# A change to a kernel

A Trainium2 kernel in Tile for eight cores. Each change is traced through the code before it is run; then its result is given, and at the end why.

## The inputs

From the reference program:

~~~python
D_MODEL = 2048
BATCH = 1
SEQ = 256
DEPTH = 1
GRID_W = 64
MEM_LEN = 256
EPS = 1e-6
NA_HEADS = 8
NA_HEAD_DIM = 128
NA_WIDTH = NA_HEADS * NA_HEAD_DIM
NA_ROWS_MAX = 8
NA_COLS = 16
MLA_HEADS = 8
MLA_Q_RANK = 512
MLA_KV_RANK = 256
MLA_NOPE_DIM = 128
MLA_ROPE_DIM = 64
MLA_V_DIM = 128
MLA_QK_DIM = MLA_NOPE_DIM + MLA_ROPE_DIM
MLA_WIDTH = MLA_HEADS * MLA_V_DIM
ROPE_THETA = 10000.0
Q_BLOCK = 128
D_MIX = NA_WIDTH + MLA_WIDTH
IN_WIDTH = 3 * NA_WIDTH + MLA_Q_RANK + MLA_KV_RANK + MLA_ROPE_DIM
X_HEADS = 4
X_HEAD_DIM = D_MODEL // X_HEADS
D_FF = ((8 * D_MODEL + 3 * 256 - 1) // (3 * 256)) * 256
kernel_name = "hybrid_natten_mla_encoder"
_drawn_inputs = setup_float32
def setup_float32(seed: int = 0) -> dict:
    key = jax.random.key(0)
    ks = jax.random.split(key, 24)
    def dense(k, shape, fan_in):
        return jax.random.normal(k, shape, jnp.float32) * (fan_in ** -0.5)
    def gain(k, shape):
        return 1.0 + 0.02 * jax.random.normal(k, shape, jnp.float32)
    L = DEPTH
    return {
        "x": jax.random.normal(ks[0], (BATCH, SEQ, D_MODEL), jnp.float32),
        "mem": jax.random.normal(ks[1], (BATCH, MEM_LEN, D_MODEL), jnp.float32),
        "ln_mix": gain(ks[2], (L, D_MODEL)),
        "w_in": dense(ks[3], (L, D_MODEL, IN_WIDTH), D_MODEL),
        "q_norm": gain(ks[4], (L, MLA_Q_RANK)),
        "kv_norm": gain(ks[5], (L, MLA_KV_RANK)),
        "w_uq": dense(ks[6], (L, MLA_Q_RANK, MLA_HEADS * MLA_QK_DIM), MLA_Q_RANK),
        "w_ukv": dense(ks[7], (L, MLA_KV_RANK, MLA_HEADS * (MLA_NOPE_DIM + MLA_V_DIM)), MLA_KV_RANK),
        "na_rpb": 0.1 * jax.random.normal(ks[8], (L, NA_HEADS, 2 * NA_ROWS_MAX - 1, 2 * NA_COLS - 1), jnp.float32),
        "na_out_norm": gain(ks[9], (L, NA_WIDTH)),
        "mla_out_norm": gain(ks[10], (L, MLA_WIDTH)),
        "w_out": dense(ks[11], (L, D_MIX, D_MODEL), D_MIX),
        "ln_mem": gain(ks[12], (L, D_MODEL)),
        "mem_norm": gain(ks[13], (L, D_MODEL)),
        "w_xq": dense(ks[14], (L, D_MODEL, D_MODEL), D_MODEL),
        "w_xk": dense(ks[15], (L, D_MODEL, D_MODEL), D_MODEL),
        "w_xv": dense(ks[16], (L, D_MODEL, D_MODEL), D_MODEL),
        "w_xo": dense(ks[17], (L, D_MODEL, D_MODEL), D_MODEL),
        "ln_ffn": gain(ks[18], (L, D_MODEL)),
        "w_gate": dense(ks[19], (L, D_MODEL, D_FF), D_MODEL),
        "w_up": dense(ks[20], (L, D_MODEL, D_FF), D_MODEL),
        "w_down": dense(ks[21], (L, D_FF, D_MODEL), D_FF),
        "final_norm": gain(ks[22], (D_MODEL,)),
    }
def setup_float32(seed=0):
    import zlib
    import numpy as np
    out = dict(_drawn_inputs(seed))
    spreads = {}
    factors = {'q_norm': 5.442,
     'kv_norm': 3.457,
     'na_out_norm': 5.333,
     'mla_out_norm': 5.487,
     'ln_mem': 8.0,
     'mem_norm': 8.0,
     'ln_ffn': 5.115,
     'final_norm': 2.828}
    for name, (base, spread) in spreads.items():
        noise = np.random.default_rng([zlib.crc32(name.encode()), seed]).standard_normal(out[name].shape)
        drawn = base * np.exp(spread * noise) if base else spread * noise
        out[name] = __import__('jax').numpy.asarray(drawn.astype(out[name].dtype))
    for name, factor in factors.items():
        out[name] = (out[name] * factor).astype(out[name].dtype)
    return out
def setup_inputs():
    return {k: jnp.asarray(v).astype(jnp.bfloat16) for k, v in setup_float32(0).items()}
~~~

## The kernel

This version passes the check below. Parts that the changes do not touch are left out, as marked.

~~~python
import numpy as np
from concourse import mybir, bass
from concourse.libnrt import PhysicalAddress, get_dma_mask_from_physical, logical_to_physical_core_id
F16 = mybir.dt.float16
F32 = mybir.dt.float32
F32R = mybir.dt.float32r
BF = mybir.dt.bfloat16
AF = mybir.ActivationFunctionType
OP = mybir.AluOpType
AX = mybir.AxisListType
ALL = ("core_a", "core_b", "hbm")
EPS = 1e-6
def input_shard_spec():
    col = (None, None, ALL)
    return {
        "w_uq": col, "w_ukv": col, "w_out": col,
        "w_xq": col, "w_xk": col, "w_xv": col, "w_xo": col,
        "w_gate": col, "w_up": col, "w_down": (None, ALL, None),
        "na_rpb": (None, ALL, None, None),
        "na_out_norm": (None, ALL), "mla_out_norm": (None, ALL),
        "ln_mem": (None, ALL), "ln_ffn": (None, ALL),
    }
def _tables():
# ... lines 24 to 27 left out
    rope = np.concatenate([np.tile(cos, (2, 1)), np.concatenate([sin, -sin], 0)], 1)
# ... lines 29 to 36 left out
    J = np.zeros((128, 128), np.float16)
# ... lines 38 to 49 left out
def _pack(d):
    off, o = {}, 0
    for k, v in d.items():
        off[k] = (o, v.shape[1])
        o += v.shape[1]
    return np.concatenate(list(d.values()), 1), off
def kernel(tc, ins, outs):
    nc = tc.nc
    V, A, T, S, Q = nc.vector, nc.scalar, nc.tensor, nc.sync, nc.gpsimd
    rope_np, s8_np, d16 = _tables()
    b16, o16 = _pack(d16)
    t_rope = nc.inline_tensor(rope_np, name="tabrope")
    t_s8 = nc.inline_tensor(s8_np, name="tabsel8")
    t16 = nc.inline_tensor(b16, name="tab16")
    t_id = nc.inline_tensor(np.eye(128, dtype=np.float16), name="tabid")
    G = [list(range(8))]
    W = {k: v[0] for k, v in ins.items() if k != "final_norm"}
    out = outs[0][0]
    SYNC = mybir.DependencyInfo(mybir.DependencyClass.Sync, mybir.DependencyReason.DATA)
    DEPTH = 4
    ET = mybir.EngineType
    ENG = {ET.PE, ET.Activation, ET.DVE, ET.Pool, ET.SP}
    with tc.sbuf_pool(name="perm", bufs=1) as PP, tc.psum_pool(name="ps", bufs=8) as PSP:
        def psum():
            return PSP.tile([128, 512], F32, name="psb", tag="psb")
        cur = [PP]
        def sb(shape, dt, name, tag=None):
            return cur[0].tile(shape, dt, name=name, tag=tag or name)
# ... lines 78 to 91 left out
        NS = 40
        with tc.collective(replica_groups=G, shared_outs=[t[:] for t in shared], sems=NS) as cc, tc.manual_schedule(engines=ENG):
            sems = list(cc.sems)
            def xch(dst, src, kind, pat):
                sem = sems.pop(0)
                inc = cc.remote_dma_broadcast_einops(dst, src, remote_sem=sem, **{kind: pat})
                cc.wait_inc(sem, inc, acquire=[dst])
            def xch_pair(dst, src):
                sem = sems.pop(0)
                inc = None
                for arm in tc.SwitchCoreId([ET.Pool], n=512):
# ... lines 103 to 108 left out
                    inc = n
                    cc.remote_dma(dst, src, remote_sem=sem, pid=pa.pnc, routing_id=pa.rid, dma_engine_mask=mask)
                cc.wait_inc(sem, inc, acquire=[dst])
            stream, depth = [], [DEPTH]
            pend = []
            def pump(n=None, after=None):
                for _ in range(len(pend) if n is None else n):
                    wload(*pend.pop(0), after=after)
                    after = None
            def wq_k(tile, src, step):
                v = rows(src)
                for k in range(0, v.shape[1], step):
                    pend.append((tile[:, k:k + step, :], v[:, k:k + step, :]))
            def wload(dst, src, after=None):
                d = S.dma_start(out=dst, in_=src)
                if after is not None:
                    tc.add_manual_dep(d.ins, after.ins.name, SYNC, reason="exchange first")
                if len(stream) >= depth[0]:
                    tc.add_manual_dep(d.ins, stream[-depth[0]].ins.name, SYNC, reason="bounded DMA queue")
                stream.append(d)
            def rows(ap):
                return ap.rearrange("(k p) c -> p k c", p=128)
            def wload_k(tile, src, step):
                v = rows(src)
                n = v.shape[1]
                for k in range(0, n, step):
                    wload(tile[:, k:k + step, :], v[:, k:k + step, :])
            id16 = sb([128, 128], F16, "id16")
            id32 = sb([128, 128], F32, "id32")
            k16 = sb([128, b16.shape[1]], F16, "k16")
            k8f = sb([8, 4, 128], F32, "k8f")
            k8 = sb([8, 4, 128], F32R, "k8")
            sel32 = sb([128, 128], F32, "sel32")
            def D(n):
                o, w = o16[n]
                return k16[:, o:o + w]
            w_out = sb([128, 16, 256], BF, "w_out")
            w_xq = sb([128, 16, 256], BF, "w_xq")
# ... lines 147 to 152 left out
            kxT = sb([128, 2, 256], F16, "kxT")
            def rsqrt(dst, src, scale=1.0):
                n = dst.shape[0]
                A.activation(dst, src, AF.Ln, bias=epst[0:n, :], scale=scale)
                A.activation(dst, dst, AF.Exp, scale=-0.5)
            def rstd_bcast(parts, sel, name):
                ps = psum()
                n = 0
                for ssd in parts:
                    w = ssd.shape[1]
                    T.matmul(ps[:, n:n + w], k8[:, sel, :], ssd, start=True, stop=True)
                    n += w
                r = sb([128, n], F32, name)
                rsqrt(r[:], ps[:, 0:n])
                return r
            def softmax_1(ps, name, scale):
                nm = sb([128, 1], F32, name + "nm")
                V.reduce_max(nm[:], ps[:, 0:256], axis=AX.X, negate=True)
                if scale is not None:
                    V.tensor_tensor(nm[:], nm[:], scale, op=OP.mult)
                return sb([128, 256], F16, name + "p"), sb([128, 1], F32, name + "rs"), sb([128, 128], F16, name + "dg"), nm, name
            def softmax_2(h, ps, scale):
                p, rs, dg, nm, name = h
                A.activation(p[:], ps[:, 0:256], AF.Exp, bias=nm[:], scale=1.0 if scale is None else scale, accum_out=rs[:])
            def softmax_3(h):
                p, rs, dg, nm, name = h
                V.reciprocal(rs[:], rs[:])
                V.tensor_scalar(dg[:], id16[:], rs[:], None, op0=OP.mult)
            def softmax_h(h):
                return h[0], h[2], h[4]
            def softmax_a(srcs, names, scales):
                hs = [softmax_1(*a) for a in zip(srcs, names, scales)]
                for h, ps, scale in zip(hs, srcs, scales):
                    softmax_2(h, ps, scale)
                    softmax_3(h)
                return [softmax_h(h) for h in hs]
            def softmax_b(h):
                p, dg, name = h
                pt = psum()
                pT = sb([128, 2, 128], F16, name + "pT")
                for kt in range(2):
                    T.matmul(pt[:, kt * 128:(kt + 1) * 128], p[:, kt * 128:(kt + 1) * 128], dg[:], start=True, stop=True)
                V.tensor_copy(pT[:].rearrange("p a b -> p (a b)"), pt[:, 0:256])
                return pT
            def ssq_a(src, name):
                t = sb(list(src.shape), BF, "sq" + name)
                A.activation(t[:], src, AF.Square)
                return t
            def ssq_b(t, name, dst):
                shp = list(t.shape)
                ps = psum()
                w = shp[-1]
                if len(shp) == 3:
                    for c in range(shp[1]):
                        T.matmul(ps[0:1, 0:w], onesb[:], t[:, c, :], start=(c == 0), stop=(c == shp[1] - 1))
                else:
                    T.matmul(ps[0:1, 0:w], onesb[:], t[:], start=True, stop=True)
                r = sb([1, w], F32R, "ssr" + name)
                cp = V.tensor_copy(r[:], ps[0:1, 0:w])
                xch(dst[:], r[:], "repeat", "R p t -> S (R p) t")
                return cp
            with tc.sbuf_pool(name="early", bufs=1) as EP, tc.sbuf_pool(name="early2", bufs=1) as EQ:
                cur[0] = EP
                w_c = EP.tile([128, 16, 128], BF, name="w_c")
                w_qk = EP.tile([128, 16, 256], BF, name="w_qk")
                w_v = EP.tile([128, 16, 128], BF, name="w_v")
                w_uq = EP.tile([128, 4, 192], BF, name="w_uq")
                w_ukv = EP.tile([128, 2, 256], BF, name="w_ukv")
                rope_t = EP.tile([128, 2, 256], F32, name="rope_t")
                brev = EP.tile([128, 2, 256], BF, name="brev")
                x_sb = EP.tile([128, 2, 2048], BF, name="x_sb", tag="xin")
                jk = u1_all[0][:].rearrange("p a b c -> p (a b c)").bitcast(BF)[:, 0:1024]
                grow = EP.tile([16, 128], BF, name="grow")
                grow2 = EP.tile([32, 128], BF, name="grow2")
                jk2 = u1_all[1][:].rearrange("p a b c -> p (a b c)").bitcast(BF)[:, 0:1024]
                w_xv = EQ.tile([128, 16, 256], BF, name="w_xv")
                warm = [w_xv[:].rearrange("p a b -> p (a b)")]
                ones32 = EP.tile([128, 128], F32, name="ones32")
                ones = EP.tile([128, 128], F32R, name="ones")
                A.dma_start(out=id16[:], in_=t_id[:, :])
                for q in range(2):
                    for h in range(2):
                        wload(x_sb[:, q, h * 1024:(h + 1) * 1024], W["x"][q * 128:(q + 1) * 128, h * 1024:(h + 1) * 1024])
                        if q + h == 0:
                            S.dma_start(out=grow[:], in_=W["ln_mix"].rearrange("(k p) -> k p", p=128))
                A.preload_act_table_set("natural_log_exp_and_others")
                V.memset(warm[0][:, 0:512], 0.0)
                V.memset(onesb[:], 1.0)
                V.memset(epst[:], EPS)
                V.memset(grow2[:], 1.0)
                V.memset(ones32[:], 1.0)
                V.tensor_copy(ones[:], ones32[:])
                def warm_pe(n):
                    ps = psum()
                    for _ in range(n):
                        T.matmul(ps[:], warm[0][:, 0:128], warm[0][:, 0:512], start=True, stop=True)
                warm_pe(6)
                r0 = 0
                for n in ("mem_norm", "q_norm", "kv_norm", None, "na_out_norm", "mla_out_norm", "ln_mem", "ln_ffn"):
                    if n is None:
                        r0 += 2
                        continue
                    v = W[n].rearrange("(k p) -> k p", p=128)
                    Q.dma_start(out=grow2[r0:r0 + v.shape[0], :], in_=v)
                    r0 += v.shape[0]
                spid = S.partition_id()
                coff = 3072 + (spid - spid // 7) * 128 - (spid // 6) * 64
                coff = nc.s_assert_within(coff, 3072, 3776, skip_runtime_bounds_check_because="pid is in range(8)")
                wload_k(w_c, W["w_in"][:, bass.ds(coff, 128)], 4)
                S.dma_start(out=k8f[:].rearrange("p a b -> p (a b)"), in_=t_s8[:, :])
                qoff = (spid // 2) * 256 + (spid - (spid // 2) * 2) * 1024
                qoff = nc.s_assert_within(qoff, 0, 1792, skip_runtime_bounds_check_because="pid is in range(8)")
                wload_k(w_qk, W["w_in"][:, bass.ds(qoff, 256)], 4)
                wload(w_uq[:], rows(W["w_uq"]))
                wload(w_ukv[:], rows(W["w_ukv"]))
                wload(rope_t[64:128].rearrange("p a b -> p (a b)"), t_rope[:, :])
                wv = rows(W["w_in"][:, bass.ds(spid * 128 + 2048, 128)])
                S.dma_start(out=k16[:], in_=t16[:, :])
                def gains(src, n, dst):
                    ps = psum()
                    T.matmul(ps[:, 0:n], src[:], id16[0:n, 0:n], start=True, stop=True)
                    V.tensor_copy(dst, ps[:, 0:n])
                def transp_mm(src, q, kg):
                    ps = psum()
                    for k in range(4):
                        T.matmul(ps[:, k * 128:(k + 1) * 128], src[:, q, (kg * 4 + k) * 128:(kg * 4 + k + 1) * 128], id16[:], start=True, stop=True)
                    return ps
                def transp_ev(ps, q, kg, goff, dst, act):
                    if not act:
                        V.tensor_tensor(dst[:, kg * 4:kg * 4 + 4, q * 128:(q + 1) * 128], ps[:].rearrange("p (a b) -> p a b", a=4),
                                        g32[:, goff + kg * 4:goff + kg * 4 + 4].unsqueeze(2).broadcast_to([128, 4, 128]), op=OP.mult)
                        return
                    for k in range(4):
                        kk = kg * 4 + k
                        A.activation(dst[:, kk, q * 128:(q + 1) * 128], ps[:, k * 128:(k + 1) * 128], AF.Copy, scale=g32[:, goff + kk:goff + kk + 1])
                class Stats:
                    def __init__(self, src, name):
                        self.src, self.name = src, name
                        self.s4 = sb([128, 2, 2], F32, "s4" + name)
                        self.s2 = sb([128, 2], F32, "s2" + name)
                    def half(self, q, h, dve=False):
                        a, b = (jk, jk2) if self.name == "x" else (xTf[:, 0:1024], xTf[:, 2048:3072])
                        v = self.src[:, q, h * 1024:(h + 1) * 1024]
                        if dve:
                            V.scalar_tensor_tensor(b, v, 1.0, v, op0=OP.mult, op1=OP.mult, accum_out=self.s4[:, q, h:h + 1])
                        else:
                            A.activation(a, v, AF.Square, accum_out=self.s4[:, q, h:h + 1])
                    def sums(self):
                        V.tensor_tensor(self.s2[:], self.s4[:, :, 0], self.s4[:, :, 1], op=OP.add)
                        self.ds = EP.tile([128, 2, 128], F32R, name="ds" + self.name, tag="ds")
                        for q in range(2):
                            V.tensor_scalar(self.ds[:, q, :], id32[:], self.s2[:, q:q + 1], None, op0=OP.mult)
                    def finish(self):
                        ps = psum()
                        T.matmul(ps[:, 0:256], ones[:], self.ds[:].rearrange("p a b -> p (a b)"), start=True, stop=True)
                        self.row = EP.tile([128, 256], F32, name="Rr" + self.name)
                        rsqrt(self.row[:], ps[:, 0:256], 1.0 / 2048)
                    def cols(self):
                        rsqrt(self.s2[:], self.s2[:], 1.0 / 2048)
                gains(grow, 16, g32[:, 0:16])
                xT = EQ.tile([128, 16, 256], F16, name="xT", tag="xT")
                xTf = xT[:].rearrange("p a b -> p (a b)").bitcast(BF)
                stx = Stats(x_sb, "x")
                for q in range(2):
                    for kg in range(4):
                        transp_ev(transp_mm(x_sb, q, kg), q, kg, 0, xT, q == 1 and kg == 3)
                        if kg % 2 == 0:
                            stx.half(q, kg // 2)
                    if q == 0:
                        V.tensor_copy(id32[:], id16[:])
                gains(grow2, 32, g32[:, 16:48])
                stx.sums()
                gc = sb([128, 1], F32, "gc")
                vpid = V.partition_id()
                V.tensor_copy(gc[:], g32[:, bass.ds(vpid + 32, 1)])
                gna, gmla = g32[:, 40:41], g32[:, 41:42]
                warm_pe(5)
                psc = psum()
                for k in range(16):
                    T.matmul(psc[:, 0:256], w_c[:, k, :], xT[:, k, :], start=(k == 0), stop=(k == 15))
                    if k == 11:
                        stx.finish()
                        stx.cols()
                c32 = sb([128, 256], F32, "c32")
                V.tensor_tensor(c32[:], psc[:, 0:256], stx.row[:], op=OP.mult)
                Q.tensor_copy(k8[:], k8f[:])
                c_snd = sb([128, 2, 256], F16, "c_snd")
                A.activation(c_snd[:, 0, :], c32[:], AF.Copy, scale=gc[:])
                V.scalar_tensor_tensor(c_snd[:, 1, :], c32[:], gc[:], c_snd[:, 0, :], op0=OP.mult, op1=OP.subtract)
                sqc = ssq_a(c32[:], "c")
                xch(c_all[:], c_snd[:], "repeat", "R p h t -> S p R h t")
                vn = sb([128, 2, 128], F16, "vn")
                stage = sb([128, 2, 256], F16, "stage")
                qk = s_all[0][:].bitcast(F16).rearrange("p (a b) -> p a b", a=2)
                pq = [psum(), psum()]
                for g in range(4):
                    for h in range(2):
                        for k in range(g * 4, g * 4 + 4):
                            T.matmul(pq[h][:, 0:256], w_qk[:, k, h * 128:(h + 1) * 128], xT[:, k, :], start=(k == 0), stop=(k == 15))
                    if g == 1:
                        ssr = ssq_b(sqc, "c", ssc)
                warm_pe(6)
                for h in range(2):
                    V.scalar_tensor_tensor(stage[:, h, :], pq[h][:, 0:256], 128 ** -0.25, stx.row[:], op0=OP.mult, op1=OP.mult)
                sem = sems.pop(0)
                for arm in tc.SwitchCoreId([ET.Pool], n=512):
                    first = arm.logical - arm.logical % 8
                    par = arm.logical % 2
                    to = logical_to_physical_core_id(first + (arm.logical % 8 ^ 1), arm.node_id_4, trn_type="TRN2")
                    mask = get_dma_mask_from_physical(arm.pa.phys, to)
                    pa = PhysicalAddress.from_phys(to)
                    cc.remote_dma(qk[:, par, :], stage[:, 1 - par, :], remote_sem=sem, pid=pa.pnc, routing_id=pa.rid, dma_engine_mask=mask)
                    Q.tensor_copy(qk[:, par, :], stage[:, par, :])
                    cc.wait_inc(sem, bin(mask).count("1"), acquire=[qk[:, 1 - par, :]])
                for r in range(4):
                    d = S.dma_start(
                        out=brev[(r % 2) * 64:(r % 2) * 64 + 64, r // 2, :].rearrange("p (a b) -> p a b", a=4),
                        in_=bass.AP(ins["na_rpb"], 31 * (7 - r) - 48, [[1, 64], [31, 4], [1, 64]]))
                    if r == 0:
                        tc.add_manual_dep(d.ins, ssr.ins.name, SYNC, reason="exchange first")
                for k in range(0, 16, 4):
                    wload(w_v[:, k:k + 4, :], wv[:, k:k + 4, :])
                mem_sb = EP.tile([128, 2, 2048], BF, name="mem_sb", tag="xin")
                for q in range(2):
                    for h in range(2):
                        wload(mem_sb[:, q, h * 1024:(h + 1) * 1024], W["mem"][q * 128:(q + 1) * 128, h * 1024:(h + 1) * 1024])
                xo = EP.tile([128, 2, 256], BF, name="xo")
                w_xk = EQ.tile([128, 16, 256], BF, name="w_xk")
                wload(xo[:], rows(W["x"][:, bass.ds(spid * 256, 256)]))
                wload_k(w_out, W["w_out"], 4)
                wq_k(w_xk, W["w_xk"], 4)
                wq_k(w_xq, W["w_xq"], 4)
                wq_k(w_xv, W["w_xv"], 4)
                wq_k(w_xo, W["w_xo"], 4)
                for h, n in ((0, "w_gate"), (1, "w_up")):
                    wq_k(wga[:, h], W[n][:, 0:256], 4)
                def attn_out(m, pT, vt, g):
                    ps = psum()
                    for q in range(2):
                        for kt in range(2):
                            T.matmul(ps[:, q * 128:(q + 1) * 128], vt[:, kt, :], pT[:, q, kt, :], start=(kt == 0), stop=(kt == 1))
                    y = sb([128, 2, 128], F16, f"y{m}")
                    w = V.tensor_scalar(y[:].rearrange("p a b -> p (a b)"), ps[:, 0:256], g, None, op0=OP.mult)
                    xch(y_all[m][:], y[:], "repeat", "R p q t -> S p R q t")
                    return ssq_a(ps[:, 0:256], f"y{m}"), w
                cos, sin = rope_t[:, 0, :], rope_t[:, 1, :]
                def rope(E, src, name):
                    t = sb([128, 256], F32, name + "t")
                    u = sb([128, 256], F32, name + "u")
                    E.tensor_tensor(t[64:128, :], src[64:128, 0:256], cos[64:128, :], op=OP.mult)
                    E.tensor_tensor(u[64:96, :], src[96:128, 0:256], sin[96:128, :], op=OP.mult)
                    E.tensor_tensor(u[96:128, :], src[64:96, 0:256], sin[64:96, :], op=OP.mult)
                    E.tensor_tensor(t[64:128, :], t[64:128, :], u[64:128, :], op=OP.add)
                    return t
                kr32 = sb([128, 256], F32, "kr32")
                Q.tensor_tensor(kr32[64:128, :], c_all[64:128, 6, 0, :], c_all[64:128, 6, 1, :], op=OP.add)
                krot = rope(Q, kr32, "kr")
                kr = sb([128, 2, 256], F16, "kr")
                Q.tensor_copy(kr[64:128, 0, :], krot[64:128, :])
                Q.tensor_tensor(kr[64:128, 1, :], krot[64:128, :], kr[64:128, 0, :], op=OP.subtract)
                def proj_T(w, k0, nk, c0, cn, p0=0):
                    ps = psum()
                    n = 0
                    for k in range(nk):
                        for h in range(2):
                            T.matmul(ps[p0:p0 + cn, 0:256], w[:, k, c0:c0 + cn], c_all[:, k0 + k, h, :], start=(n == 0), stop=(n == 2 * nk - 1))
                            n += 1
                    return ps
                psr = proj_T(w_uq, 0, 4, 128, 64, 64)
                psn = []
                for q in range(2):
                    ps = psum()
                    T.matmul(ps[:, 0:256], qk[:, 0, q * 128:(q + 1) * 128], qk[:, 1, :], start=True, stop=False)
                    T.matmul(ps[:, 0:256], D("J"), brev[:, q, :], start=False, stop=False)
                    T.matmul(ps[:, 0:256], D("J"), D("mask"), start=False, stop=True)
                    psn.append(ps)
                psq = proj_T(w_uq, 0, 4, 0, 128)
                qr = sb([128, 2, 256], F16, "qr")
                qn = sb([128, 2, 256], F16, "qn")
                qrot = rope(V, psr, "qr")
                A.activation(qr[64:128, 0, :], qrot[64:128, :], AF.Copy)
                hn = [softmax_1(psn[q], f"na{q}", None) for q in range(2)]
                for q in range(2):
                    softmax_2(hn[q], psn[q], None)
                A.activation(qn[:, 0, :], psq[:, 0:256], AF.Copy)
                V.tensor_tensor(qr[64:128, 1, :], qrot[64:128, :], qr[64:128, 0, :], op=OP.subtract)
                Rkv = rstd_bcast([ssc[:]], 1, "Rkv")
                psk = proj_T(w_ukv, 4, 2, 0, 128)
                ps = psum()
                for kt in range(2):
                    T.matmul(ps[:, 2 * kt:2 * kt + 2], ssc[:, kt * 128:(kt + 1) * 128], k8[:, 0:2, 0], start=True, stop=True)
                RC = sb([128, 2, 2], F32, "RC")
                kn = sb([128, 2, 256], F16, "kn")
                kn32 = sb([128, 256], F32, "kn32", tag="c32")
                V.tensor_tensor(kn32[:], psk[:, 0:256], Rkv[:], op=OP.mult)
                A.activation(kn[:, 0, :], kn32[:], AF.Copy)
                V.tensor_tensor(qn[:, 1, :], psq[:, 0:256], qn[:, 0, :], op=OP.subtract)
                V.tensor_tensor(kn[:, 1, :], kn32[:], kn[:, 0, :], op=OP.subtract)
                rsqrt(RC[:].rearrange("p a b -> p (a b)"), ps[:, 0:4])
                V.tensor_scalar(RC[:, :, 0], RC[:, :, 0], 192 ** -0.5, None, op0=OP.mult)
                softmax_3(hn[0])
                softmax_3(hn[1])
                psv = [None, None]
                def v_proj(q):
                    psv[q] = psum()
                    for k in range(16):
                        T.matmul(psv[q][:, 0:128], xT[:, k, q * 128:(q + 1) * 128], w_v[:, k, :], start=(k == 0), stop=(k == 15))
                def v_evac(q):
                    A.activation(vn[:, q, :], psv[q][:, 0:128], AF.Copy, scale=stx.s2[:, q:q + 1])
                v_proj(0)
                v_evac(0)
                ps = psum()
                vm = sb([128, 2, 128], F16, "vm")
                for kt in range(2):
                    n = 0
                    for k in range(2):
                        for h in range(2):
                            T.matmul(ps[:, kt * 128:(kt + 1) * 128], c_all[:, 4 + k, h, kt * 128:(kt + 1) * 128], w_ukv[:, k, 128:256], start=(n == 0), stop=(n == 3))
                            n += 1
                for kt in range(2):
# ... lines 473 to 483 left out
                memT = EQ.tile([128, 16, 256], F16, name="memT")
                stm = Stats(mem_sb, "m")
                mT = {}
                def mem_mm(n):
                    mT[n] = transp_mm(mem_sb, n // 4, n % 4)
                def mem_ev(n, act):
                    transp_ev(mT.pop(n), n // 4, n % 4, 16, memT, act)
                def pT_mm(hs):
                    pt = psum()
                    for q in range(2):
                        for kt in range(2):
                            c = q * 256 + kt * 128
                            T.matmul(pt[:, c:c + 128], hs[q][0][:, kt * 128:(kt + 1) * 128], hs[q][2][:], start=True, stop=True)
                    return pt
                def pT_ev(pt, name, act):
                    pT = sb([128, 2, 2, 128], F16, name + "pT")
                    d = pT[:].rearrange("p a b c -> p (a b c)")
                    if act:
                        A.activation(d, pt[:], AF.Copy)
                    else:
                        V.tensor_copy(d, pt[:])
                    return pT
# ... lines 506 to 517 left out
                sqn = attn_out(0, pTn, vn, gna)
                pump(1, after=sqn[1])
                ptm = pT_mm(hm)
                pTm = pT_ev(ptm, "ml", True)
# ... lines 522 to 529 left out
                for ct in range(2):
                    for q in range(2):
                        T.matmul(pst[:, ct * 256 + q * 128:ct * 256 + (q + 1) * 128], xo[:, q, ct * 128:(ct + 1) * 128], id16[:], start=True, stop=True)
                ssr = ssq_b(sqm[0], "y1", ssy[1])
                pump(7, after=ssr)
                mem_ev(2, False)
                mem_ev(3, True)
# ... lines 537 to 544 left out
                def bc(r):
                    return r.unsqueeze(1).broadcast_to([128, 2, 128])
                def v2(ap):
                    return ap.rearrange("p (a b) -> p a b", a=2)
                x1 = [sb([128, 2, 128], F32, f"x1{q}") for q in range(2)]
                x2 = [sb([128, 2, 128], F32, f"x2{q}") for q in range(2)]
                def send_norm(xt, goff, dst, q, nm):
                    u = sb([128, 2, 128], F16, f"u{nm}{q}")
                    w = V.tensor_tensor(u[:], xt[:], g32[:, goff:goff + 2].unsqueeze(2).broadcast_to([128, 2, 128]), op=OP.mult)
                    xch(dst[:], u[:], "repeat", "R p c t -> S p R c t")
                    return ssq_a(xt[:], f"{nm}{q}"), w
                def out_mm(m):
                    ps = psum()
                    for ct in range(2):
                        for r in range(8):
                            T.matmul(ps[:, ct * 256:(ct + 1) * 256], w_out[:, m * 8 + r, ct * 128:(ct + 1) * 128],
                                     y_all[m][:, r].rearrange("p a b -> p (a b)"), start=(r == 0), stop=(r == 7))
                    return ps[:].rearrange("p (a b) -> p a b", a=2)
                def xk_mm(dt, ps, k0, k1):
                    for k in range(k0, k1):
                        T.matmul(ps[:, 0:256], w_xk[:, k, dt * 128:(dt + 1) * 128], memT[:, k, :], start=(k == 0), stop=(k == 15))
                vx = PP.tile([128, 2, 256], F16, name="vx")
                def xv_mm(kt, ps, k0, k1):
                    for k in range(k0, k1):
                        T.matmul(ps[:, 0:256], memT[:, k, kt * 128:(kt + 1) * 128], w_xv[:, k, :], start=(k == 0), stop=(k == 15))
                def xv_evac(kt, ps):
                    A.activation(vx[:, kt, :], ps[:, 0:256], AF.Copy, scale=stm.s2[:, kt:kt + 1])
                def kx_evac(dt, ps):
                    V.scalar_tensor_tensor(kxT[:, dt, :], ps[:, 0:256], 512 ** -0.5, stm.row[:], op0=OP.mult, op1=OP.mult)
                pn = out_mm(0)
                Rn = rstd_bcast([ssy[0][:]], 2, "Rn")
                t1 = sb([128, 2, 256], F32, "t1")
                stm.half(0, 1, True)
                mem_mm(6)
                mem_ev(6, False)
# ... lines 580 to 582 left out
                for q in range(2):
# ... lines 584 to 588 left out
                    if q == 0:
                        Rm = rstd_bcast([ssy[1][:]], 2, "Rm")
                V.tensor_tensor(t1[:], pn, Rn[:].unsqueeze(1).broadcast_to([128, 2, 256]), op=OP.mult)
                V.tensor_tensor(t1[:], t1[:], xTo, op=OP.add)
                stm.half(0, 0)
                sqa = []
                for q in range(2):
                    c = slice(q * 128, (q + 1) * 128)
                    t2 = sb([128, 2, 128], F32, f"t2{q}", tag="t2")
                    V.tensor_tensor(t2[:], pm[q], bc(Rm[:, c]), op=OP.mult)
                    V.tensor_tensor(x1[q][:], t1[:, :, c], t2[:], op=OP.add)
                    sqa.append(send_norm(x1[q], 42, u1_all[q], q, "a"))
                pump(3, after=sqa[1][1])
                psx = [psum()]
                xk_mm(0, psx[0], 0, 12)
                ssa = [ssq_b(sqa[q][0], f"a{q}", ss1[q]) for q in range(2)]
                pump(3, after=ssa[1])
                xk_mm(0, psx[0], 12, 16)
                stm.half(1, 0)
                stm.half(1, 1, True)
                stm.sums()
                V.tensor_copy(sel32[:], D("selsum"))
                psx.append(psum())
                xk_mm(1, psx[1], 0, 16)
                def xq(q):
                    ps = psum()
                    for dt in range(2):
                        for k in range(16):
                            T.matmul(ps[:, dt * 128:(dt + 1) * 128], w_xq[:, k, dt * 128:(dt + 1) * 128], u1_all[q][:, k // 2, k % 2, :], start=(k == 0), stop=(k == 15))
                        if dt == 0:
                            R1 = rstd_bcast([ss1[q][:]], 3, f"R1{q}")
                    qx = sb([128, 2, 128], F16, f"qx{q}")
                    V.tensor_tensor(qx[:], v2(ps[:, 0:256]), bc(R1[:]), op=OP.mult)
                    return qx
                def xs(q, qx):
                    ps = psum()
                    for dt in range(2):
                        T.matmul(ps[:, 0:256], qx[:, dt, :], kxT[:, dt, :], start=(dt == 0), stop=(dt == 1))
                    sx = sb([128, 256], F32, f"sx{q}")
                    w = A.activation(sx[:], ps[:, 0:256], AF.Copy)
                    xch_pair(s_all[q][:], sx[:])
                    pump((3, 4)[q], after=w)
                    return sx
                stm.finish()
                for d in range(2):
                    kx_evac(d, psx[d])
                qxs = [xq(0)]
                stm.cols()
                ps = psum()
                xv_mm(0, ps, 0, 6)
# ... lines 639 to 645 left out
                def sx_add(q):
                    V.tensor_tensor(s_all[q][:], sxs[q][:], s_all[q][:], op=OP.add)
# ... lines 648 to 653 left out
            with tc.sbuf_pool(name="late", bufs=1, reuse_waits="tile") as LP:
                wgb = LP.tile([128, 16, 896], BF, name="wgb")
                w_d = LP.tile([128, 5, 2048], BF, name="w_d")
                w_d5 = LP.tile([128, 2, 512], BF, name="w_d5")
                for n, a, b, c in (("w_gate", 256, 704, 0), ("w_up", 256, 640, 512)):
                    for k in range(0, 16, 2):
                        pend.append((wgb[:, k:k + 2, c:c + b - a], rows(W[n][:, a:b])[:, k:k + 2, :]))
                for k in range(0, 16, 8):
                    pend.append((wgb[:, k:k + 8, 448:512], rows(W["w_up"][:, 640:704])[:, k:k + 8, :]))
                pend.append((gfin[:], bass.AP(ins["final_norm"], 0, [[0, 16], [256, 8], [1, 256]])))
                wd5 = W["w_down"][640:704, :].rearrange("p (a b c) -> p b a c", a=2, b=2)
                for f in (0, 1, 2, 3, 5, 4):
                    for h in range(2):
                        if f == 5:
                            pend.append((w_d5[64 * h:64 * h + 64, :, :], wd5[:, h]))
                        else:
                            pend.append((w_d[:, f, h * 1024:(h + 1) * 1024], W["w_down"][f * 128:(f + 1) * 128, h * 1024:(h + 1) * 1024]))
                def xout(q, pT):
                    ps = psum()
                    for c in range(2):
                        for kt in range(2):
                            T.matmul(ps[:, c * 128:(c + 1) * 128], vx[:, kt, c * 128:(c + 1) * 128], pT[:, kt, :], start=(kt == 0), stop=(kt == 1))
                    return ps
                def osend(q, ps):
                    o_s = sb([128, 2, 128], F16, f"o_s{q}")
                    cp = V.tensor_copy(o_s[:], v2(ps[:, 0:256]))
                    xch(o_all[q], o_s[:], "repeat", "R p c t -> S p R c t")
                    return cp
# ... lines 682 to 684 left out
                po = xout(0, pTa)
                pump(2, after=osend(0, po))
                softmax_3(hb)
                warm[0] = w_out[:].rearrange("p a b -> p (a b)")
                warm_pe(2)
                pTb = softmax_b(softmax_h(hb))
                warm_pe(2)
                pump(2, after=osend(1, xout(1, pTb)))
                warm_pe(1)
                sqb, sqw, x2t = [], [], []
                for q in range(2):
# ... lines 696 to 702 left out
                    sqw.append(w)
                pump(1, after=sqw[0])
                pump(None, after=sqw[1])
                for q in range(2):
                    ps = psum()
                    for ct in range(2):
                        T.transpose(ps[:, ct * 128:(ct + 1) * 128], x2[q][:, ct, :], id32[:])
                    ssq_b(sqb[q], f"b{q}", ss2[q])
                    x2t.append(sb([128, 256], F32, f"xs{q}"))
# ... lines 712 to 716 left out
                def v3(ap):
                    return ap.rearrange("p (a b) -> p a b", b=128)
                def act(q, gp, up, np, nt, dsts):
                    gs = sb([128, 2, 128], F32, "gs")
                    ex = sb([128, 2, 128], F32, "ex")
                    us = sb([128, 2, 128], F32, "us")
                    g_, e_, u_ = gs[0:np, 0:nt, :], ex[0:np, 0:nt, :], us[0:np, 0:nt, :]
                    rb = R2[q][0:np, :].unsqueeze(1).broadcast_to([np, nt, 128])
                    rbu = rb if up[1] == 0 else R2[q][up[1]:up[1] + np, :].unsqueeze(1).broadcast_to([np, nt, 128])
                    V.tensor_tensor(g_, gp, rb, op=OP.mult)
                    A.activation(e_, g_, AF.Exp, scale=-1.0)
                    V.tensor_tensor(u_, up[0], rbu, op=OP.mult)
                    A.activation(e_, e_, AF.Ln, bias=1.0)
                    Q.tensor_tensor(u_, g_, u_, op=OP.mult)
                    A.activation(e_, e_, AF.Exp, scale=-1.0)
                    for d in dsts:
                        V.tensor_tensor(d, u_, e_, op=OP.mult)
                def gate_up(q, part):
                    def mm(ps, col, w):
                        for k in range(16):
                            T.matmul(ps[:, col * 128:(col + 1) * 128], w[:, k], u2_all[q][:, k // 2, k % 2, :], start=(k == 0), stop=(k == 15))
                    ps = psum()
                    if part < 2:
                        for h in range(2):
                            for m in range(2):
                                mm(ps, h * 2 + m, wga[:, h, :, m * 128:(m + 1) * 128] if part == 0 else wgb[:, :, h * 512 + m * 128:h * 512 + (m + 1) * 128])
                        if part == 0:
                            R2[q] = rstd_bcast([ss2[q][:]], 3, f"R2{q}")
                        act(q, v3(ps[:, 0:256]), (v3(ps[:, 256:512]), 0), 128, 2, [aT[q][:, part * 2:part * 2 + 2, :]])
                    elif part == 2:
                        for h in range(2):
                            mm(ps, h, wgb[:, :, h * 512 + 256:h * 512 + 384])
                        act(q, v3(ps[:, 0:128]), (v3(ps[:, 128:256]), 0), 128, 1, [aT[q][:, 4:5, :]])
                    else:
                        mm(ps, 0, wgb[:, :, 384:512])
                        act(q, v3(ps[0:64, 0:128]), (v3(ps[64:128, 0:128]), 64), 64, 1, [aT[q][0:64, 5:6, :], aT[q][64:128, 5:6, :]])
                def down(q, half, mid=None):
                    last = q == 1 and half == 1
                    h0 = half * 1024
                    pp = [psum(), psum()]
                    def mm(i, f):
                        n = half * 2 + i
                        if f == 5:
                            T.matmul(pp[i][:], aT[q][64 * i:64 * i + 64, 5, :], w_d5[64 * i:64 * i + 64, half, :], start=False, stop=False)
                        else:
                            T.matmul(pp[i][:], aT[q][:, f, :], w_d[:, f, n * 512:(n + 1) * 512], start=(f == 0), stop=(f == 4))
                    def send(i, a, b):
                        c = h0 + i * 512
                        xch(d_all[q][half][:, a:b], part[q][:, h0 + a:h0 + b], "rearrange", "R (S p) n -> S (R p) n")
                    order = [0, 1, 2, 3, 5, 4]
                    if last:
                        for i in range(2):
                            c = h0 + 512 * i
                            if i == 0:
                                for f in order:
                                    mm(0, f)
                                A.activation(part[q][:, c:c + 512], pp[0][:], AF.Copy)
                            else:
                                pe = [pp[1], psum()]
                                for f in order:
# ... lines 777 to 784 left out
                        return cp
                    else:
                        for f in order:
                            for i in range(2):
# ... lines 789 to 793 left out
                def final_a(q, his):
                    if q not in fin:
                        fin[q] = psum()
                        if q:
                            T.matmul(fin[q][:, 0:256], id32[:], x2r[q][:], start=True, stop=False)
                    for ch in his:
                        T.matmul(fin[q][:, 0:256], D("t8")[:, 7 - ch:135 - ch], d_all[q][ch // 4][:, (ch % 4) * 256:(ch % 4 + 1) * 256], start=(q == 0 and ch == 0), stop=(ch == 7))
                ss3 = [sb([128, 1], F32, f"ss3{q}") for q in range(2)]
                def final_b(q):
                    jk3 = sb([128, 256], BF, f"jk3{q}", tag="jk3")
                    if q == 0:
                        x3 = sb([128, 256], F32, "x3", tag="xs0")
                        V.tensor_tensor(x3[:], fin[q][:, 0:256], x2r[q][:], op=OP.add)
                        fin[q] = x3
                    return A.activation(jk3[:], fin[q][:, 0:256], AF.Square, accum_out=ss3[q][:])
                def final_c(q):
                    ps = psum()
                    T.matmul(ps[:, 0:1], sel32[:], ss3[q][:], start=True, stop=True)
                    r3 = sb([128, 1], F32, f"r3{q}")
                    rsqrt(r3[:], ps[:, 0:1])
                    fo = sb([128, 256], BF, f"fo{q}")
                    V.scalar_tensor_tensor(fo[:], fin[q][:, 0:256], r3[:], gfin[:], op0=OP.mult, op1=OP.mult)
                    xch(f_all[q], fo[:], "repeat", "R p c -> S p R c")
                def store(q):
                    S.dma_start(out=bass.AP(outs[0], q * 128 * 2048, [[256, 128], [32768, 8], [1, 256]]), in_=f_all[q])
# ... lines 819 to 842 left out
~~~

## The check

Each version is built for the chip and then run in the instruction-level simulator with its race detector on. The run must end, and the outputs must be finite and agree with the reference within bounds. A version can fail by a data race, a semaphore race, a deadlock, NaN or inf, wrong values, a read of memory that it has not written, or a refusal by the build. The simulator fills memory that was never written with NaN and refuses most reads of bytes that still belong to an earlier tile. Tile gives a tile its slot at its first write; tiles of one tag take their slots in the order in which the code first writes them, while other ready work may be reordered; a deadlock over slots is found when the kernel is built.

## Change 1, to the kernel above

~~~diff
--- before.py
+++ after.py
@@ -262,12 +262,9 @@
                 S.dma_start(out=k8f[:].rearrange("p a b -> p (a b)"), in_=t_s8[:, :])
                 qoff = (spid // 2) * 256 + (spid - (spid // 2) * 2) * 1024
                 qoff = nc.s_assert_within(qoff, 0, 1792, skip_runtime_bounds_check_because="pid is in range(8)")
+                wload(w_uq[:], rows(W["w_uq"]))
                 wload_k(w_qk, W["w_in"][:, bass.ds(qoff, 256)], 4)
-                wload(w_uq[:], rows(W["w_uq"]))
-                wload(w_ukv[:], rows(W["w_ukv"]))
-                wload(rope_t[64:128].rearrange("p a b -> p (a b)"), t_rope[:, :])
                 wv = rows(W["w_in"][:, bass.ds(spid * 128 + 2048, 128)])
-                S.dma_start(out=k16[:], in_=t16[:, :])
                 def gains(src, n, dst):
                     ps = psum()
                     T.matmul(ps[:, 0:n], src[:], id16[0:n, 0:n], start=True, stop=True)
@@ -277,9 +274,9 @@
                     for k in range(4):
                         T.matmul(ps[:, k * 128:(k + 1) * 128], src[:, q, (kg * 4 + k) * 128:(kg * 4 + k + 1) * 128], id16[:], start=True, stop=True)
                     return ps
-                def transp_ev(ps, q, kg, goff, dst, act):
+                def transp_ev(ps, q, kg, goff, dst, act, E=V):
                     if not act:
-                        V.tensor_tensor(dst[:, kg * 4:kg * 4 + 4, q * 128:(q + 1) * 128], ps[:].rearrange("p (a b) -> p a b", a=4),
+                        E.tensor_tensor(dst[:, kg * 4:kg * 4 + 4, q * 128:(q + 1) * 128], ps[:].rearrange("p (a b) -> p a b", a=4),
                                         g32[:, goff + kg * 4:goff + kg * 4 + 4].unsqueeze(2).broadcast_to([128, 4, 128]), op=OP.mult)
                         return
                     for k in range(4):
@@ -315,31 +312,35 @@
                 stx = Stats(x_sb, "x")
                 for q in range(2):
                     for kg in range(4):
-                        transp_ev(transp_mm(x_sb, q, kg), q, kg, 0, xT, q == 1 and kg == 3)
-                        if kg % 2 == 0:
+                        transp_ev(transp_mm(x_sb, q, kg), q, kg, 0, xT, q == 1 and kg == 3, Q if q == 0 and kg == 3 else V)
+                        if kg % 2 == 0 and q + kg < 3:
                             stx.half(q, kg // 2)
-                    if q == 0:
-                        V.tensor_copy(id32[:], id16[:])
+                stx.half(1, 1)
+                Q.tensor_copy(id32[:], id16[:])
                 gains(grow2, 32, g32[:, 16:48])
                 stx.sums()
                 gc = sb([128, 1], F32, "gc")
                 vpid = V.partition_id()
                 V.tensor_copy(gc[:], g32[:, bass.ds(vpid + 32, 1)])
                 gna, gmla = g32[:, 40:41], g32[:, 41:42]
-                warm_pe(5)
+                warm_pe(2)
                 psc = psum()
                 for k in range(16):
                     T.matmul(psc[:, 0:256], w_c[:, k, :], xT[:, k, :], start=(k == 0), stop=(k == 15))
-                    if k == 11:
-                        stx.finish()
-                        stx.cols()
+                    if k == 3 or k == 7:
+                        warm_pe(1)
+                warm_pe(2)
+                stx.finish()
+                stx.cols()
                 c32 = sb([128, 256], F32, "c32")
                 V.tensor_tensor(c32[:], psc[:, 0:256], stx.row[:], op=OP.mult)
                 Q.tensor_copy(k8[:], k8f[:])
                 c_snd = sb([128, 2, 256], F16, "c_snd")
                 A.activation(c_snd[:, 0, :], c32[:], AF.Copy, scale=gc[:])
-                V.scalar_tensor_tensor(c_snd[:, 1, :], c32[:], gc[:], c_snd[:, 0, :], op0=OP.mult, op1=OP.subtract)
+                clo = V.scalar_tensor_tensor(c_snd[:, 1, :], c32[:], gc[:], c_snd[:, 0, :], op0=OP.mult, op1=OP.subtract)
                 sqc = ssq_a(c32[:], "c")
+                wload(w_ukv[:], rows(W["w_ukv"]), after=clo)
+                wload(rope_t[64:128].rearrange("p a b -> p (a b)"), t_rope[:, :])
                 xch(c_all[:], c_snd[:], "repeat", "R p h t -> S p R h t")
                 vn = sb([128, 2, 128], F16, "vn")
                 stage = sb([128, 2, 256], F16, "stage")
@@ -370,6 +371,7 @@
                         in_=bass.AP(ins["na_rpb"], 31 * (7 - r) - 48, [[1, 64], [31, 4], [1, 64]]))
                     if r == 0:
                         tc.add_manual_dep(d.ins, ssr.ins.name, SYNC, reason="exchange first")
+                S.dma_start(out=k16[:], in_=t16[:, :])
                 for k in range(0, 16, 4):
                     wload(w_v[:, k:k + 4, :], wv[:, k:k + 4, :])
                 mem_sb = EP.tile([128, 2, 2048], BF, name="mem_sb", tag="xin")
~~~

### Trace

1. The hunks in order.
- `w_uq` now loads before `w_qk`. The `w_ukv`, `rope_t` and `k16` loads leave this place.
- `transp_ev` gains a parameter `E=V` and issues its `tensor_tensor` on `E`. Its operands are a `psb` PSUM tile, `g32` and a slice of `dst`.
- The x transpose loop passes `Q if q == 0 and kg == 3 else V`. The statistics half (1,1) moves behind the loop, and the `id32` copy moves from V to Q.
- `warm_pe(5)` becomes `warm_pe(2)`, with single warm matmuls after k=3 and k=7 and two after the loop. `stx.finish` and `stx.cols` move behind the `psc` loop.
- `clo` names the low-part instruction. The `w_ukv` load follows it through `after=clo`, and `rope_t` follows that load.
- The `k16` load moves behind the four `brev` loads.

2. Load order on S. `w_uq` goes to its own tile, 4 x 192 BF, first read by `proj_T(w_uq, 0, 4, 128, 64, 64)`. Does putting it ahead of `w_qk` break the bounded queue? `wload` ties each entry to `stream[-4]`, always an earlier entry on the same engine. The four `w_c` loads come just before, so `w_uq` ties to the first of them and the first `w_qk` piece to the second. Every edge points backward, so no cycle arises here.

3. The statistics halves. The new condition is `kg % 2 == 0 and q + kg < 3`. For q=0, kg=0 gives half(0,0) and kg=2 gives half(0,1), with sum 2. For q=1, kg=0 gives half(1,0), with sum 1; kg=2 has sum 3 and is skipped. The added `stx.half(1, 1)` supplies the fourth. All four columns of `s4` are therefore written before `sums()` reads them. The scratch output `jk` is written by the same engine A as before and never read, so nothing depends on its contents.

4. The transposes, run by hand through the changed call.
- q=0, kg=0: `act` is False, E is V. `V.tensor_tensor` reads the PSUM tile as [128,4,128], which is 512 fp32 or one bank, and multiplies by `g32` from SBUF. That is one PSUM tensor input on VectorE, which is legal.
- q=0, kg=3: `act` is `q == 1 and kg == 3`, hence False. The last argument is Q, so the branch `if not act:` is taken with E = `nc.gpsimd`.
- q=1, kg=0: E is V again.
- q=1, kg=3: `act` is True, so the ScalarE copies run and E is unused.

So exactly one instruction changes engine: `E.tensor_tensor(dst[:, 12:16, 0:128], ps[:]...)` on GpSimd.

5. Where does that `ps` live? `transp_mm` starts with `ps = psum()` and returns it after four matmuls. `psum()` is `PSP.tile([128, 512], F32, name="psb", tag="psb")`, and `PSP` is `tc.psum_pool(name="ps", bufs=8)`. The operand is a PSUM bank, with no copy into SBUF between. The Trainium skill's page on PSUM states that GpSimd can neither read nor write PSUM, and that a GpSimd operation with a PSUM operand fails the back end's verifier.

6. Could the engine be rerouted, or the branch not be traced? `Q` is bound to `nc.gpsimd` at the top, not to the engine-agnostic namespace, and `tc.manual_schedule(engines=ENG)` lists Pool. The loop is a Python loop, unrolled while the kernel is built, so q=0, kg=3 is always emitted, on every core. Nothing conditions it on data or core number. The instruction is illegal as written.

7. The other new Pool instruction, `Q.tensor_copy(id32[:], id16[:])`. Both operands are SBUF tiles of [128,128], fp16 in and fp32 out. `id16` comes from the A-queue DMA. The first reader of `id32` is `V.tensor_scalar(self.ds[:, q, :], id32[:], ...)` in `sums()`, traced later, so Tile records the dependency and orders it. This one is legal: it names no PSUM.

8. The `psc` loop. Do the warm matmuls inside it disturb the accumulation? `warm_pe(1)` takes a fresh `psb` tile, and two live tiles do not share a bank, so its `start=True` clears bits of another bank. `psc` keeps its own bits from k=0 to k=15. Slots: `psc`, two single warm tiles, one warm tile with two matmuls and the one of `finish` make five tiles of eight, and the warm ones have no later reader. `stx.row` is written by `finish()` before `V.tensor_tensor(c32[:], psc[:, 0:256], stx.row[:], ...)` in program order. `cols()` rewrites `s2` after `sums()` has read it, and `v_evac` reads it later. No fault shows.

9. The new wait `after=clo`. Can S block something that `clo` needs? `clo` needs `c32`, `gc` and `c_snd[:, 0, :]`. Behind those stand `w_c`, `xT`, `g32` and `stx.row`, fed by x, `grow`, `id16` and the Q loads of `grow2`, all issued before `w_ukv`. The `w_qk` loads ahead of it depend only on earlier loads. The edge runs V to S and is not closed back. `w_ukv` is first read at `proj_T(w_ukv, 4, 2, 0, 128)`, and `rope_t` first at `rope(Q, kr32, "kr")`, both well after their writes in the code.

10. The `k16` move. Its printed readers are `D("J")` and `D("mask")` in the `psn` loop, then `D("selsum")` and `D("t8")`, all traced after the new place. It sits on S behind the first `brev` load, which waits for `ssr`, the copy inside `ssq_b`. That copy needs `sqc` and `onesb`, not `k16`, so there is no cycle. Lines inside `xch_pair` and `down` are left out, but this change does not touch them.

11. Weighing. The reordered loads, the new wait, the moved statistics and the extra warm matmuls each close on printed lines. The Pool `tensor_tensor` on a PSUM tile at q=0, kg=3 closes on none: it is certain on every schedule and is met while the kernel is built, before any simulated value, race or wait could matter. The forecast is a refusal by the build because GpSimd has a PSUM operand.

Verdict before the run: the build refuses it (chance of passing: 2 in 100).

### Result

The version was refused by the build.

~~~text
ValueError: I-225 (InstTensorTensor): ins[0], tensor 'psb_220', is in PSUM, which the Pool engine (nc.gpsimd) cannot read or write, and the compiler refuses it. Issue this instruction on nc.vector or nc.scalar, or give it a tensor in SBUF
~~~

## Trying a fix

Steps 4 and 5 found it: InstTensorTensor I-225, with psb_220 as ins[0], is the Pool evacuation at q=0, kg=3. A repair needs an engine that reaches PSUM. The existing ScalarE branch provides one and still relieves VectorE, so the call is the place to mend.

~~~diff
--- before.py
+++ after.py
@@ -313,5 +313,5 @@
                 for q in range(2):
                     for kg in range(4):
-                        transp_ev(transp_mm(x_sb, q, kg), q, kg, 0, xT, q == 1 and kg == 3, Q if q == 0 and kg == 3 else V)
+                        transp_ev(transp_mm(x_sb, q, kg), q, kg, 0, xT, kg == 3)
                         if kg % 2 == 0 and q + kg < 3:
                             stx.half(q, kg // 2)
~~~

Both kg=3 evacuations now use four ScalarE copies with the same per-partition gains, writing the same xT columns. The default E=V leaves no Pool reader of PSUM; the other printed Pool computations read SBUF. No tile or slot is added. The remaining risk is a hidden fault from the moved k16 load, should a left-out line read it earlier, or from the clo wait; the printed lines show neither. Chance of passing: 90 in 100.

The patched version passed the check.

The run confirms that the build accepts the patched version and that the whole passes the check; it was not run on a chip. The patch cures the fault. It gives up the use of Pool for this evacuation and adds four copies to ScalarE's queue, while VectorE stays relieved as the change intended. Keeping the evacuation on VectorE at the same call would also be legal. The parameter `E=V` remains, but no printed call passes a value for it.

## Why change 1 failed

The rule that decides the case stands in the message and in the Trainium skill's PSUM page alike: GpSimd can neither read nor write PSUM, and the compiler refuses such an operand. Before the change, `transp_ev` issued its `tensor_tensor` on `V` and its copies on `A`, two engines that may read PSUM; that protected these lines.

On a chip. The build refuses this version, so no program exists and nothing reaches a chip.

The trace in hindsight. The forecast was right, and steps 4 and 5 decided it. Step 4's "exactly one instruction changes engine" holds of the transposes alone: the `id32` copy moves from V to Pool as well, as steps 1 and 7 say. The trace named no second fault. The passing patched version supports, for the check, the findings of no fault in the steps on the statistics halves, load order, warm matmuls, the `after=clo` wait and the `k16` move, since its patch alters none of them; no run tested any of these hunks alone. The verdict rested on no left-out line, though the definition of `g32` and some possible readers of `k16` are not printed.

To carry over. When a change moves an instruction to `nc.gpsimd`, through an engine parameter included, trace each operand back to its pool for every loop trip that takes the new engine; an operand from a PSUM pool makes it illegal.
